# A change to a kernel

A Trainium2 kernel in raw Bass. Each change is traced through the code before it is run; then its result is given, and at the end why.

## The inputs

From the reference program:

~~~python
D_MODEL = 1024
BATCH = 1
SEQ = 512
DEPTH = 2
N_A_LAYERS = DEPTH // 2
N_B_LAYERS = DEPTH - N_A_LAYERS
HEAD_DIM = 64
EPS = 1e-6
ROPE_THETA = 10000.0
MLSTM_HEADS = 4
MLSTM_DV = (3 * D_MODEL // 4) // MLSTM_HEADS
MLSTM_DQK = MLSTM_DV // 2
MLSTM_QK_W = MLSTM_HEADS * MLSTM_DQK
MLSTM_V_W = MLSTM_HEADS * MLSTM_DV
MLSTM_CHUNK = 64
GATE_SOFTCAP = 15.0
M_INIT = -1e30
SWA_Q_HEADS = (3 * D_MODEL // 4) // HEAD_DIM
SWA_KV_HEADS = 4
SWA_Q_W = SWA_Q_HEADS * HEAD_DIM
SWA_KV_W = SWA_KV_HEADS * HEAD_DIM
SWA_WINDOW = 128
MEM_TOKENS = 256
MEM_HEADS = 4
MEM_HEAD_DIM = (D_MODEL // 4) // MEM_HEADS
MEM_W = MEM_HEADS * MEM_HEAD_DIM
A_IN_W = 2 * MLSTM_QK_W + 2 * MLSTM_V_W + 2 * MLSTM_HEADS + MEM_W
B_IN_W = SWA_Q_W + MEM_W
MIX_W = MLSTM_V_W + MEM_W
D_FF = ((8 * D_MODEL // 3 + 255) // 256) * 256
CHUNK = 64
Q_BLOCK = 128
N_MIXERS = 2
HEAD_DIM_2 = 128
N_MEM = 256
MEM_WIDTH = MEM_HEADS * HEAD_DIM_2
MIX_WIDTH = 2 * D_MODEL
CONV_WIDTH = MIX_WIDTH - MEM_WIDTH
def setup_inputs(seed=0):
    out = dict(first_inputs(seed))
    for name, value in second_inputs(seed + 1).items():
        if name != "x":
            out[name + "_2"] = value
    return out
def setup_inputs(seed=0):
    import zlib
    import numpy as np
    out = dict(_drawn_inputs(seed))
    spreads = {}
    factors = {'sinks_b': 6.921,
     'mem_ln_g_2': 7.032,
     'mem_ln_b_2': 8.0,
     'a_conv_b_2': 8.0,
     'a_ln_g_2': 6.067,
     'a_ln_b_2': 8.0,
     'a_post_b_2': 3.908,
     'b_w_mkv_2': 4.938,
     'b_post_b_2': 5.681}
    for name, (base, spread) in spreads.items():
        noise = np.random.default_rng([zlib.crc32(name.encode()), seed]).standard_normal(out[name].shape)
        drawn = base * np.exp(spread * noise) if base else spread * noise
        out[name] = __import__('jax').numpy.asarray(drawn.astype(out[name].dtype))
    for name, factor in factors.items():
        out[name] = (out[name] * factor).astype(out[name].dtype)
    return out
~~~

## The kernel

This version passes the check below. Parts that the changes do not touch are left out, as marked.

~~~python
import math
from contextlib import contextmanager
import numpy as np
import concourse.bass as bass
from concourse import mybir
F32 = mybir.dt.float32
F32R = mybir.dt.float32r
I32 = mybir.dt.int32
ALU = mybir.AluOpType
ACT = mybir.ActivationFunctionType
AX = mybir.AxisListType
ENG = mybir.EngineType
P = 128
D = 1024
KB = D // P
SEQ = 512
NT = SEQ // P
MEMT = 2
MEM = MEMT * P
EPS = 1e-6
LN_EPS = 1e-5
NEG = -1e30
UNIT = 2048
LH, LQK, LV = 4, 96, 192
# ... lines 25 to 30 left out
SH, SKV, HD = 12, 4, 64
DFF = 2816
FB = DFF // P
CONVW, TAPS = 1536, 31
CB = CONVW // P
AH = 12
IH, IHD = 8, 64
# ... lines 38 to 51 stand in the diff
K_ID, K_ONE = 0, 128
K_BLOCK = 256
K_TRI, K_SWA, K_CAUS, K_INV = K_BLOCK, K_BLOCK + 128, K_BLOCK + 384, K_BLOCK + 896
# ... lines 55 to 79 left out
class Signal:
# ... lines 81 to 84 left out
    def value(self, more=0):
        n = self.n + more
        return n if self.trip is None else self.trip + n
    def now(self, more=0):
        return self.sem, self.value(more)
    def mark(self, ins, by=1):
        ins.then_inc(self.sem, by)
        return self.expect(by)
# ... lines 93 to 96 left out
def loop(nc, trips, engines, per_trip):
    before = {s: s.n for s in Signal.every}
    with nc.Fori(0, trips, engines=engines) as i:
        for s, by in per_trip.items():
            s.trip = i * by
        yield i
    real = {s: s.n - before[s] for s in Signal.every if s.n != before[s]}
    assert real == {s: b for s, b in per_trip.items() if b}, {s.sem.name: b for s, b in real.items()}
    for s, by in per_trip.items():
        s.trip, s.n = None, before[s] + trips * by
def weave(*lists):
    at = [((i + 0.5) / len(steps), n, i) for n, steps in enumerate(lists) for i in range(len(steps))]
    for _, n, i in sorted(at):
        lists[n][i]()
def wait(engine, *tokens):
    for sem, value in tokens:
        if isinstance(value, int) and value <= 0:
            continue
        engine.wait_ge(sem, value)
# ... lines 116 to 122 left out
def build(nc, x_in, mem_in, mem2_in, pos_in, cols_in, rows_in, const_in, weights_in, out):
    pe, act, dve, pool, sp = nc.tensor, nc.scalar, nc.vector, nc.gpsimd, nc.sync
    Signal.every = []
    sig = lambda name: Signal(nc, name)
# ... lines 127 to 134 stand in the diff
    full = sig("group_full")
    free = [sig(f"bank{b}_read") for b in range(8)]
    A, V, G = sig("act_done"), sig("dve_done"), sig("pool_done")
    n_units = weights_in.shape[0]
    at = [16512]
    def place(name, shape, dtype=F32, offset=None):
        size = 4 * int(np.prod(shape[1:]))
        if offset is None:
            offset, at[0] = at[0], at[0] + (size + 31) // 32 * 32
        return nc.alloc_sbuf_tensor_at(name, shape, dtype, offset=offset)
    const = place("const", [P, N_CONST])
    cols = place("cols", [P, N_COLS])
    row_a = place("row_a", [P, D])
    row_b = place("row_b", [P, D])
# ... lines 149 to 154 stand in the diff
    XH = place("XH", [P, KB, SEQ], F32R)
    XL = place("XL", [P, KB, SEQ], F32R)
    RAW = [place(f"RAW{j}", [P, UNIT]) for j in range(2)]
    WH = [place(f"WH{j}", [P, UNIT], F32R) for j in range(2)]
    WL = [place(f"WL{j}", [P, UNIT], F32R) for j in range(2)]
    big = at[0]
    BIG = (229344 - big) // 32 * 32
    assert BIG >= 2 * FB * SEQ * 4, BIG
    S_buf = [place(f"S{j}", [P, SEQ], offset=x_base + 2048 * j) for j in range(4)]
# ... lines 164 to 166 left out
    scr = place("scr", [P, 2048], offset=x_base + 24576)
    mix_x = place("mix_x", [P, NT, D], offset=x_base)
    HH = place("HH", [P, FB, SEQ], F32R, offset=big)
    HL = place("HL", [P, FB, SEQ], F32R, offset=big + FB * SEQ * 4)
    xn = place("xn", [P, NT, D], offset=big + 73728)
    mix_b = place("mix_b", [P, NT, D], offset=big)
# ... lines 173 to 181 left out
    kv_tok = place("kv_tok", [P, NT, 2 * SKV * HD], offset=big + 16384)
    kT = place("kT", [P, 2, SEQ], offset=big + 24576)
    kT_swapped = place("kT_swapped", [P, 2, SEQ], offset=big + 28672)
    qT = place("qT", [P, KB, SEQ], offset=big + 45184)
# ... lines 186 to 193 stand in the diff
               place("conv_in_1", [P, CH, SEQ + PAD], offset=misc)]
    kv2 = [place("kv2_0", [P, 2048], offset=misc + 13056), place("kv2_1", [P, 2048], offset=misc + 12288)]
    S_mem = [place(f"Sm{j}", [P, MEM], offset=misc + 21248 + 1024 * j) for j in range(4)]
    T_mem = [place(f"Tm{j}", [P, MEM], offset=misc + 25344 + 1024 * j) for j in range(3)]
# ... lines 198 to 217 left out
    bank = [nc.alloc_psum_tensor(f"bank{b}", [P, SEQ], F32) for b in range(8)]
    ring = [0, 0]
    def product_bank():
        b = ring[0] % 4
        ring[0] += 1
        wait(pe, free[b].now())
        return b
    spare = [4, 4]
    def spare_bank():
        b = spare[0] + ring[1] % spare[1]
        ring[1] += 1
        wait(pe, free[b].now())
        return b
    ident = const[:, K_ID:K_ID + P]
# ... lines 232 to 238 stand in the diff
    t_pos = loaded.mark(sp.dma_start(pos[:, :], pos_in), 16)
    mem_tok = [place(f"mem_tok{m}", [P, MEMT, D], offset=big + 57344 + 8192 * m) for m in range(2)]
    for m, src in enumerate((mem_in, mem2_in)):
        loaded.mark(sp.dma_start(mem_tok[m][:, :, :], src[0].rearrange("(t p) d -> p t d", p=P)), 16)
# ... lines 243 to 246 left out
        rows_in[R_GATE:N_ROWS].rearrange("(a n) -> a n", a=1).partition_broadcast(P)), 16)
    def quiet():
        return [s.now() for s in (A, V, G, full, used, lo, *free)]
# ... lines 250 to 256 stand in the diff
        for j in range(2):
            sp.wait_ge(lo.sem, i * 2 + (j - 1))
            sp.dma_start(RAW[j][:, :], weights_in[i * 2 + j]).then_inc(raw[j].sem, 16)
    rest_by = [dve]
    def low_parts_on(engine):
        rest_by[0] = engine
        wait(engine, lo.now())
    def split_next():
# ... lines 265 to 267 left out
        wait(act, raw[j].expect(16), used.now())
# ... lines 269 to 272 left out
        pe.matmul(ps, ah, bh, start=first, stop=False)
        pe.matmul(ps, ah, bl, start=False, stop=False)
        return pe.matmul(ps, al, bh, start=False, stop=last)
    def unit_steps(n, epilogue, widths=(P, P), first=0):
        state, results, steps = {}, [], []
# ... lines 278 to 280 left out
        def block(c, w, at, kb):
# ... lines 282 to 285 left out
            mm = three_passes(bank[b][0:w, 0:n], WH[j][:, s], WL[j][:, s], XH[:, kb, first:first + n],
# ... lines 287 to 294 left out
        for c, w in enumerate(widths):
            steps += [lambda c=c, w=w, at=at, kb=kb: block(c, w, at, kb) for kb in range(KB)]
            at += w
        steps.append(end)
        return steps
# ... lines 300 to 308 stand in the diff
            wait(pe, (lo.sem, used.value(1)))
            if ready is not None:
                wait(pe, ready[ks[-1]])
            for t in range(tiles):
                if k0 == 0:
                    banks.append(product_bank())
                for kb in ks:
                    th, tl, k = tokens(kb)
                    tt = slice(first + t * P, first + (t + 1) * P)
                    s = slice((kb - k0) * n, (kb - k0 + 1) * n)
                    mm = three_passes(bank[banks[t]][:, 0:n], th[:, k, tt], tl[:, k, tt],
                                      WH[j][:, s], WL[j][:, s], kb == 0, kb == k_blocks - 1)
                if t == tiles - 1:
                    token = used.mark(mm)
                elif end:
                    token = full.mark(mm)
                if end:
                    results.append((banks[t], token))
# ... lines 327 to 332 stand in the diff
    def settle():
        dve.tensor_copy(small[:, 204:205], ident[:, 0:1])
    def inverse_root(v, eps):
        t = V.mark(dve.tensor_scalar(v, v, eps, None, ALU.add))
# ... lines 337 to 339 left out
    def rms_scale(src, tiles, ready, junk=None):
        wait(act, *ready)
        wait(dve, *ready)
        junk = junk or (scr[:, 0:D], scr[:, D:2 * D])
        for t in range(tiles):
            if t % 2:
                A.mark(act.activation(junk[0], src[:, t, :], ACT.Square, scale=1.0 / 32,
                                      accum_out=small[:, t:t + 1]))
            else:
                V.mark(dve.tensor_tensor_reduce(junk[1], src[:, t, :], src[:, t, :], 1.0 / D, 0.0,
                                                ALU.mult, ALU.add, small[:, t:t + 1]))
            wait(act, A.now())
            wait(dve, V.now())
        wait(dve, A.now())
        inverse_root(small[:, 0:tiles], EPS)
    def turn_split(src, tiles, ready, g=None, b=None, first=0):
        n = tiles * P
        wait(pe, *ready)
        for kb in range(KB):
            k = spare_bank()
            for t in range(tiles):
                mm = pe.transpose(bank[k][:, t * P:(t + 1) * P], src[:, t, kb * P:(kb + 1) * P], ident)
            token = full.mark(mm)
            ps = bank[k][:, 0:n]
            high, low = XH[:, kb, first:first + n], XL[:, kb, first:first + n]
            wait(act, token)
            wait(dve, token)
            if b is not None:
                plain = scr2[kb % 2][:, 0:n]
                wait(act, V.now())
                u = A.mark(act.activation(plain, ps, ACT.Identity, scale=col(g, kb), bias=col(b, kb)))
                wait(act, u)
                h = free[k].mark(act.activation(high, plain, ACT.Copy))
                wait(dve, h)
                V.mark(dve.tensor_tensor(low, plain, high.bitcast(F32), ALU.subtract))
            else:
                scale = 1.0 if g is None else col(g, kb)
                h = A.mark(act.activation(high, ps, ACT.Copy, scale=scale))
                wait(dve, h)
                free[k].mark(dve.scalar_tensor_tensor(out=low, in0=ps, scalar=scale, in1=high.bitcast(F32),
# ... lines 380 to 404 stand in the diff
        return {s: per[s.sem.name] for s in Signal.every if s.sem.name in per}
    def weights_per_trip(units, more):
        per = {hi: units, lo: units, used: units, raw[0]: 8 * units, raw[1]: 8 * units}
# ... lines 408 to 422 stand in the diff
            yield [(stage, step - d) for stage, d in reversed(list(zip(stages, delays))) if 0 <= step - d < count]
    def pipeline(jobs, stages, delays=(0, 2, 3, 4)):
        spare[:] = [0, 8]
        for step in staggered(len(jobs), stages, delays):
# ... lines 427 to 430 left out
    def turn_probabilities(i, width, ready):
        wait(pe, ready)
        k = spare_bank()
        for c in range(width // P):
            mm = pe.transpose(bank[k][:, c * P:(c + 1) * P], scratch[0][i % len(scratch[0])][:, c * P:(c + 1) * P], ident)
        token = full.mark(mm)
        wait(act, token)
        return free[k].mark(act.activation(scratch[1][i % len(scratch[1])][:, 0:width], bank[k][:, 0:width], ACT.Copy))
    def softmax(i, k, width, scale, token, mask=None, sink=None):
        S = scratch[0][i % len(scratch[0])][:, 0:width]
        ps = bank[k][:, 0:width]
# ... lines 442 to 459 left out
    def reciprocal_of_sum(i, ready, sink=False, width=0):
        wait(dve, ready)
        if sink:
            wait(dve, V.mark(dve.tensor_tensor(stat(2, i), stat(2, i), stat(3, i), ALU.add)))
        v = V.mark(dve.reciprocal(stat(4, i), stat(2, i)))
        if width:
            wait(dve, v)
            S = scratch[0][i % len(scratch[0])][:, 0:width]
            v = V.mark(dve.tensor_scalar(S, S, stat(4, i), None, ALU.mult))
        return v
    def memory_first(layer, qb, ready):
        wait(pe, *ready)
# ... lines 472 to 484 left out
        def values(i, job):
# ... lines 486 to 492 left out
            wait(dve, full.mark(mm), recip)
# ... lines 494 to 496 left out
    def memory_keys():
# ... lines 498 to 502 left out
        turn_split(m1, MEMT, [token], g=GC_MEM[0])
        turn_split(m1, MEMT, [], g=GC_MEM[1], first=MEM)
        def keys(dst):
            def epilogue(results):
                for c, (b, token) in enumerate(results):
                    wait(act, token)
                    free[b].mark(act.activation(dst(c), bank[b][:, 0:MEM], ACT.Copy))
            return epilogue
        for layer in range(2):
# ... lines 512 to 518 left out
        turn_split(m2, MEMT, [token], g=GC_LNG, b=GC_LNB)
        for layer in range(2):
# ... lines 521 to 524 left out
            wait(act, *bank_tokens())
            parked.mark(act.dma_start(mem_park[layer], kv[:, :]), 16)
    def fetch_memory(layer):
        wait(pool, parked.now(), *quiet())
        return pooled.mark(pool.dma_start(kv2[layer][:, :], mem_park[layer]), 16)
    def layer_norm_stats(src, t):
        for c in range(2):
            v = V.mark(dve.bn_stats(small[:, 108 + 12 * t + 6 * c:114 + 12 * t + 6 * c], src[:, 512 * c:512 * c + 512]))
        wait(dve, v)
        v = V.mark(dve.bn_aggr(small[:, 100 + 2 * t:102 + 2 * t], small[:, 108 + 12 * t:120 + 12 * t]))
        wait(dve, v)
        inverse_root(small[:, 101 + 2 * t:102 + 2 * t], LN_EPS)
    def mlstm():
        wait(dve, *bank_tokens())
# ... lines 539 to 557 left out
        wait(dve, full.mark(mm))
# ... lines 559 to 564 left out
        for h in range(LH):
            if h:
                wait(dve, full.now())
# ... lines 568 to 574 left out
        for h in range(2 * LH):
# ... lines 576 to 578 left out
            wait(act, full.mark(mm))
            free[k].mark(act.activation(qkT[0:LQK, h, :], bank[k][0:LQK, :], ACT.Copy,
                                        scale=1.0 if h < LH else LQK ** -0.5))
        for c in range(2):
# ... lines 583 to 586 left out
            wait(act, full.mark(mm))
            free[k].mark(act.activation(mqT[:, c, :], bank[k][:, :], ACT.Copy))
        wait(dve, *bank_tokens())
        wait(pe, *bank_tokens())
        jobs = [(t, h) for t in range(NT) for h in range(LH)]
        got = {}
        def scores(i, job):
# ... lines 594 to 599 left out
            wait(dve, full.now())
# ... lines 601 to 624 left out
        def values(i, job):
# ... lines 626 to 629 left out
            for s in range(t + 1):
                mm = pe.matmul(bank[k][:, 0:LV], scratch[1][i % len(scratch[1])][:, s * P:(s + 1) * P],
                               proj[:, s, COL_V + h * LV:COL_V + (h + 1) * LV], start=s == 0, stop=s == t)
            wait(act, full.mark(mm), recip)
            m = free[k].mark(act.activation(mixed[:, t, h * LV:(h + 1) * LV], bank[k][:, 0:LV], ACT.Copy,
                                            scale=stat(4, i)))
        pipeline(jobs, [scores, divide, turn, values])
        wait(act, *bank_tokens())
        for i, (t, h) in enumerate(jobs):
# ... lines 639 to 645 stand in the diff
            for h in range(LH):
                s = slice(h * LV, (h + 1) * LV)
                v = V.mark(dve.scalar_tensor_tensor(out=mixed[:, t, s], in0=mixed[:, t, s],
                                                    scalar=small[:, 64 + 4 * t + h:65 + 4 * t + h],
# ... lines 650 to 685 left out
    def rotate(buf, heads, ready):
        wait(dve, *ready)
# ... lines 688 to 704 left out
    def sliding():
        rotate(q_tok, SH, bank_tokens())
        wait(pe, V.now(), *bank_tokens())
        for src, blocks, dst in ((q_tok, KB, qT), (kv_tok, 2, kT)):
            for c in range(blocks):
# ... lines 710 to 712 left out
                wait(act, full.mark(mm))
                free[k].mark(act.activation(dst[:, c, :], bank[k][:, :], ACT.Copy))
        wait(pe, *bank_tokens())
        wait(dve, *bank_tokens())
# ... lines 717 to 722 left out
        def scores(i, job):
# ... lines 724 to 729 left out
            mm = pe.matmul(bank[k][:, 0:w], qT[r, h // 2, t * P:(t + 1) * P],
# ... lines 731 to 737 left out
        def values(i, job):
# ... lines 739 to 743 left out
            for c in range(n):
                mm = pe.matmul(bank[k][:, 0:HD], scratch[1][i % len(scratch[1])][:, c * P:(c + 1) * P],
                               kv_tok[:, t - n + 1 + c, 256 + (h // 3) * HD:256 + (h // 3 + 1) * HD],
                               start=c == 0, stop=c == n - 1)
            wait(dve, full.mark(mm), recip)
            free[k].mark(dve.tensor_scalar(mixed[:, t, h * HD:(h + 1) * HD], bank[k][:, 0:HD],
# ... lines 750 to 757 stand in the diff
            for j in range(2):
                def hidden(results):
                    (bg, tg), (bu, tu) = results
                    wait(act, tg, V.now())
                    a = free[bg].mark(act.activation(silu[j], bank[bg][:, :], ACT.Silu))
                    wait(dve, a, tu, A.now())
                    v = free[bu].mark(dve.tensor_tensor(silu[j], silu[j], bank[bu][:, :], ALU.mult))
                    wait(act, v)
                    a = A.mark(act.activation(HH[:, i * 2 + j, :], silu[j], ACT.Copy))
                    wait(dve, a)
# ... lines 768 to 787 stand in the diff
    row = load_row(row_a, R_MIXPOST[0])
    mlstm()
# ... lines 790 to 806 stand in the diff
            for j in range(2):
                unit_features(SEQ, epilogue_of(i * 2 + j))
    def to_feature(dst, first, func=ACT.Copy):
        def of(unit):
            def epilogue(results):
                for c, (b, token) in enumerate(results):
                    wait(act, token)
# ... lines 814 to 847 stand in the diff
            wait(pool, read[i - 4] if i >= 4 else full.now())
            got[i] = G.mark(pool.tensor_copy(q_ring[i % 4][:, :], job["query"]))
        def scores(i, job):
# ... lines 851 to 855 left out
            if job["bias"] is not None:
                S = S_ring[i % len(S_ring)][:, 0:w]
                wait(dve, token)
                wait(dve, job["bias"](S))
# ... lines 860 to 868 left out
        def values(i, job):
# ... lines 870 to 872 left out
            for c in range(n):
                mm = pe.matmul(bank[k][:, 0:P], job["value"](c), T_ring[i % len(T_ring)][:, c * P:(c + 1) * P],
                               start=c == 0, stop=c == n - 1)
            wait(act, full.mark(mm))
            free[k].mark(act.activation(job["out"], bank[k][:, 0:P], ACT.Copy))
        for step in staggered(len(jobs), [stage_query, scores, divide, turn, values], (0, 2, 4, 5, 6)):
# ... lines 879 to 888 left out
    def gate_units(i):
        return unit_steps(SEQ, to_feature(gate, 0, ACT.Silu)(i * 2)) + \
            unit_steps(SEQ, to_feature(gate, 0, ACT.Silu)(i * 2 + 1))
# ... lines 892 to 898 stand in the diff
    unit_features(SEQ, to_feature(Y, AH + 2)(0))
    wait(dve, *quiet())
    for half in conv_in:
        v = V.mark(dve.memset(half[:, :, 0:PAD], 0.0))
    def convolve(out, src, c, n):
        def pair(k):
            for tap in range(k, min(k + 2, TAPS)):
# ... lines 906 to 911 left out
                else:
                    wait(dve, V.now(-1))
                    V.mark(dve.scalar_tensor_tensor(out=acc, in0=src(tap), scalar=w, in1=acc,
                                                    op0=ALU.mult, op1=ALU.add))
        def both():
            wait(dve, V.now())
            V.mark(dve.tensor_tensor(out, out, odd_taps[:, 0:n], ALU.add))
            wait(dve, V.now())
        return [lambda k=k: pair(k) for k in range(0, TAPS, 2)] + [both]
    low_parts_on(pool)
    for half in range(2):
        with loop(nc, CH // 2, everyone, signals(PER_CONV)) as i:
            made = {}
            def glu(j):
                def epilogue(results):
                    (ba, ta), (bg, tg) = results
                    wait(act, tg)
                    a = free[bg].mark(act.activation(silu[j], bank[bg][:, :], ACT.Sigmoid))
                    wait(dve, a, ta)
                    made[j] = free[ba].mark(dve.tensor_tensor(conv_in[half][:, i * 2 + j, PAD:PAD + SEQ], silu[j],
                                                              bank[ba][:, :], ALU.mult))
# ... lines 933 to 940 left out
    wait(pe, *quiet())
    wait(act, V.now())
    wait(pool, *quiet())
    with loop(nc, NT, everyone, signals(PER_GATE3)) as i:
        whole = convolve(Y[:, i + CH, :], lambda k: conv_in[1][:, i, k:k + SEQ], i + CH, SEQ)
        quarters = []
        for j in range(2):
            quarters += convolve(Y[:, CB - 2 + j, bass.ds(i * P, P)],
                                 lambda k, j=j: conv_in[1][:, CH - 2 + j, bass.ds(i * P + k, P)], CB - 2 + j, P)
# ... lines 950 to 965 stand in the diff
        v = V.mark(dve.tensor_tensor(Y[:, c, :], Y[:, c, :], mean, ALU.subtract))
# ... lines 967 to 989 stand in the diff
        def epilogue(results):
            for (dst, w), (b, token) in zip(targets, results):
                wait(act, token)
                free[b].mark(act.activation(dst, bank[b][0:w, :], ACT.Copy))
# ... lines 994 to 998 left out
    wait(pe, *bank_tokens())
    wait(dve, *bank_tokens())
    k = spare_bank()
    for t in range(NT):
        mm = pe.transpose(bank[k][:, t * P:(t + 1) * P], dvT[:, t * P:(t + 1) * P], ident)
    wait(act, full.mark(mm))
    free[k].mark(act.activation(d_val[:, :, :], bank[k][:, :].rearrange("p (t d) -> p t d", t=NT), ACT.Copy))
    k = spare_bank()
    for t in range(NT):
        mm = pe.transpose(bank[k][:, t * IH:(t + 1) * IH], wiT[0:IH, t * P:(t + 1) * P], const[0:IH, K_ID:K_ID + IH])
    wait(dve, full.mark(mm))
# ... lines 1010 to 1012 left out
    for e in (pe, dve, act, pool):
        wait(e, *bank_tokens(), V.now())
# ... lines 1015 to 1053 left out
    for e in (pe, act, dve, pool):
        wait(e, *quiet())
    with loop(nc, AH // 3, everyone, signals(PER_GATE4)) as i:
        jobs = []
        memory = memory_jobs(i, 1)
        for g in range(3):
            h = i * 3 + g
            for t in range(NT):
                w = (t + 1) * P
                def bias(S, h=h, t=t, w=w):
# ... lines 1064 to 1067 left out
                jobs.append({"query": Y[:, h, t * P:(t + 1) * P], "keys": dkT[:, 0:w], "width": w, "bias": bias,
                             "value": lambda c: d_val[:, c, :], "out": Y[:, h, t * P:(t + 1) * P]})
            jobs.append(memory[g])
# ... lines 1071 to 1080 stand in the diff
        flat = block.reshape(P, -1)
        unit = np.zeros((P, UNIT), np.float32)
        unit[:, :flat.shape[1]] = flat
        units.append(unit)
    def rows_of(w):
        return w.reshape(-1, P, w.shape[1]).transpose(1, 0, 2)
    def token_chunks(w, n, per_unit=4):
        r = rows_of(w)
        for c in range(0, w.shape[1], n):
            for k in range(0, r.shape[1], per_unit):
                add(r[:, k:k + per_unit, c:c + n])
    def feature_blocks(w, pairs):
        r = rows_of(w)
        for p in pairs:
            both = np.zeros((P, KB, 256), np.float32)
            at = 0
            for c, n in p:
# ... lines 1098 to 1103 stand in the diff
        feature_blocks(a["w_mem_kv"][layer], run(0, 2))
        token_chunks(a["w_mem_kv"][layer][:, 256:], 256, per_unit=8)
    for w in (a["a_w_mkv_2"][0], a["b_w_mkv_2"][0]):
        feature_blocks(w, run(0, 4))
        token_chunks(w[:, 512:], 512)
    def first(layer):
# ... lines 1110 to 1117 left out
    token_chunks(a["w_kv"], 512)
    first(1)
    w = a["a_w_in_2"][0]
# ... lines 1121 to 1127 stand in the diff
    at_ki = at_qi + IH * IHD
    at_mq = at_ki + IHD + IH
    feature_blocks(w, [((at_ki, IHD), (at_ki + IHD, IH))])
    feature_blocks(w, run(at_qi, 4))
    feature_blocks(w, run(at_kv, 2))
# ... lines 1133 to 1139 stand in the diff
    from concourse.bass_utils import run_bass_kernel_spmd
    a = {k: np.asarray(v) for k, v in inputs.items()}
    def by_feature(v):
# ... lines 1143 to 1154 stand in the diff
        "positions": np.ascontiguousarray(a["positions"].reshape(NT, P).T),
        "cols": np.ascontiguousarray(cols), "rows": rows, "constants": constants(),
        "weights": pack_weights(a),
    }
    nc = bacc.Bacc("TRN2", target_bir_lowering=False, num_devices=1)
    args = [nc.dram_tensor(n, v.shape, mybir.dt.from_np(v.dtype), kind="ExternalInput").ap()
# ... lines 1161 to 1165 left out
~~~

## The check

Each version is built for the chip and then run in the instruction-level simulator with its race detector on. The run must end, and the outputs must be finite and agree with the reference within bounds. A version can fail by a data race, a semaphore race, a deadlock, NaN or inf, wrong values, a read of memory that it has not written, or a refusal by the build. The simulator fills memory that was never written with NaN and refuses most reads of bytes that still belong to an earlier tile.

## Change 1, to the kernel above

~~~diff
--- before.py
+++ after.py
@@ -38,14 +38,15 @@
 TOPK = SEQ // 4
 MIXB = 2048 // P
 ALPHA = 4.0 ** 0.25
-GC_MIX, GC_FFN, GC_KV, GC_MEM, GC_LNG, GC_LNB = (0, 8), (16, 24), 32, (40, 48), 56, 64
-GC_TAP = 72
+GC_MEM, GC_LNG, GC_LNB = (0, 8), 16, 24
+GC_TAP = 32
 GC_CB = GC_TAP + CB * TAPS
 GC_CG, GC_CBETA = GC_CB + CB, GC_CB + 2 * CB
 N_COLS = GC_CB + 3 * CB
 R_MIXPOST, R_FFNPOST = (0, 2048), (1024, 3072)
 R_APG, R_APB, R_BPG, R_BPB = 4096, 5120, 6144, 7168
-R_MLSTM = 8192
+R_MIXPRE, R_FFNPRE, R_KV = (8192, 9216), (10240, 11264), 12288
+R_MLSTM = 13312
 R_GATE = R_MLSTM + LH * LV
 R_SINK = R_GATE + 2 * LH
 N_ROWS = R_SINK + SH
@@ -127,8 +128,9 @@
     loaded = sig("loaded")
     parked = sig("parked")
     mem_park = nc.dram_tensor("mem_park", (2, P, 2048), F32, kind="Internal").ap()
+    stored = sig("stored")
     pooled = sig("pool_loads")
-    rows = sig("rows")
+    in_row_a, in_row_b = sig("in_row_a"), sig("in_row_b")
     raw = [sig("raw_even"), sig("raw_odd")]
     hi, lo = sig("split_hi"), sig("split_lo")
     used = sig("unit_used")
@@ -149,6 +151,9 @@
     small = place("small", [P, 256])
     rotary = place("rotary", [P, 2, NT, 32])
     minus_half = small[:, 240:256]
+    rms_eps, ln_eps = small[:, 224:228], small[:, 228:232]
+    mix_squares, mix_root = small[:, 80:88], small[:, 88:92]
+    x_root = small[:, 0:4]
     small_rows = place("small_rows", [P, 32])
     x_res = place("x_res", [P, NT, D])
     x_base = at[0]
@@ -186,8 +191,11 @@
     Y = place("Y", [P, MIXB, SEQ], offset=big)
     gate = place("gate", [P, MIXB, SEQ], offset=big + 32768)
     YH = place("YH", [P, KB, SEQ], F32R, offset=big + 32768)
-    YL = place("YL", [P, KB, SEQ], F32R, offset=big + 49152)
     misc = big + 65536
+    YL = place("YL", [P, KB, SEQ], F32R, offset=misc)
+    squared = [place(f"squared{j}", [P, SEQ], offset=misc + 16384 + 2048 * j) for j in range(4)]
+    mean = place("mean", [P, SEQ], offset=misc + 24576)[:, :]
+    dev = place("dev", [P, SEQ], offset=misc + 26624)[:, :]
     PAD = TAPS - 1
     CH = CB // 2
     conv_in = [place("conv_in_0", [P, CH, SEQ + PAD], offset=big + 32768),
@@ -232,7 +240,9 @@
     ones = const[:, K_ONE:K_ONE + P]
     def col(base, k):
         return cols[:, base + k:base + k + 1]
-    wait(pool, G.mark(pool.memset(minus_half, -0.5)))
+    G.mark(pool.memset(minus_half, -0.5))
+    G.mark(pool.memset(rms_eps, EPS))
+    wait(pool, G.mark(pool.memset(ln_eps, LN_EPS)))
     loaded.mark(sp.dma_start(const[:, 0:K_END_1], const_in[:, 0:K_END_1]), 16)
     loaded.mark(sp.dma_start(cols[:, :], cols_in), 16)
     pos = place("pos", [P, NT], I32, offset=x_base)
@@ -250,7 +260,7 @@
     def load_row(dst, start, n=D):
         wait(pool, *quiet())
         src = rows_in[start:start + n].rearrange("(a n) -> a n", a=1).partition_broadcast(P)
-        return rows.mark(pool.dma_start(dst[:, 0:n], src), 16)
+        return (in_row_a if dst is row_a else in_row_b).mark(pool.dma_start(dst[:, 0:n], src), 16)
     for j in range(2):
         sp.dma_start(RAW[j][:, :], weights_in[j]).then_inc(raw[j].sem, 16)
     with nc.Fori(1, n_units // 2, engines=[ENG.SP]) as i:
@@ -300,9 +310,9 @@
     def unit_features(n, epilogue, widths=(P, P), first=0):
         for step in unit_steps(n, epilogue, widths, first):
             step()
-    def chunk_tokens(n, k_blocks, tiles, tokens, epilogue, per_unit=4, first=0, ready=None):
+    def chunk_steps(n, k_blocks, tiles, tokens, epilogue, per_unit=4, first=0, ready=None):
         banks, results = [], []
-        for k0 in range(0, k_blocks, per_unit):
+        def unit(k0):
             ks = range(k0, min(k0 + per_unit, k_blocks))
             end = ks[-1] == k_blocks - 1
             j = used.n % 2
@@ -327,6 +337,10 @@
             if end:
                 epilogue(results)
             split_next()
+        return [lambda k0=k0: unit(k0) for k0 in range(0, k_blocks, per_unit)]
+    def chunk_tokens(*args, **more):
+        for step in chunk_steps(*args, **more):
+            step()
     from_x = lambda kb: (XH, XL, kb)
     from_y = lambda kb: (XH, XL, kb) if kb < KB else (YH, YL, kb - KB)
     from_h = lambda kb: (HH, HL, kb)
@@ -380,25 +394,81 @@
                                                       op0=ALU.mult, op1=ALU.subtract))
         wait(pe, V.now(), *[f.now() for f in free[4:]])
     scr2 = [place(f"scr2_{j}", [P, MEM], offset=big + 53248 + 1024 * j) for j in range(2)]
-    def rms_turn(src, g, ready):
-        rms_scale(src, NT, ready)
-        for t in range(NT):
-            token = V.mark(dve.tensor_scalar(xn[:, t, :], src[:, t, :], small[:, t:t + 1], None, ALU.mult))
-        turn_split(xn, NT, [token], g=g)
-    def post_norm_add(mix, ready, row):
-        rms_scale(mix, NT, ready)
-        wait(dve, row)
-        for t in range(NT):
-            token = V.mark(dve.scalar_tensor_tensor(out=mix[:, t, :], in0=mix[:, t, :], scalar=small[:, t:t + 1],
-                                                    in1=row_a[:, :], op0=ALU.mult, op1=ALU.mult))
-            wait(dve, token)
-            token = V.mark(dve.tensor_tensor(x_res[:, t, :], x_res[:, t, :], mix[:, t, :], ALU.add))
-        return token
-    def copy_out(dst):
+    def root_on_pool(v, eps, ready):
+        wait(pool, *ready)
+        wait(pool, G.mark(pool.tensor_tensor(v, v, eps[:, 0:v.shape[-1]], ALU.add)))
+        return G.mark(pool.tensor_tensor(v, v, minus_half[:, 0:v.shape[-1]], ALU.pow))
+    def turn_tile(src, t, ready):
+        wait(pe, ready)
+        banks = []
+        for half in range(2):
+            k = spare_bank()
+            for q in range(4):
+                kb = 4 * half + q
+                mm = pe.transpose(bank[k][:, q * P:(q + 1) * P], src[:, t, kb * P:(kb + 1) * P], ident)
+            banks.append((k, full.mark(mm)))
+        return banks
+    def parts_of_tile(t, banks):
+        for half, (k, token) in enumerate(banks):
+            ps = bank[k][:, :].rearrange("p (q n) -> p q n", q=4)
+            high = XH[:, 4 * half:4 * half + 4, t * P:(t + 1) * P]
+            low = XL[:, 4 * half:4 * half + 4, t * P:(t + 1) * P]
+            wait(act, token)
+            h = A.mark(act.activation(high, ps, ACT.Copy))
+            wait(dve, h)
+            free[k].mark(dve.tensor_tensor(low, ps, high.bitcast(F32), ALU.subtract))
+    def norm_and_turn(mix=None, row=None, pre=None, squares=True):
+        for e in (act, dve, pool):
+            wait(e, *quiet())
+        added, turned = {}, {}
+        if mix is not None:
+            two = mix_squares.rearrange("p (t c) -> p t c", c=2)
+            total = G.mark(pool.tensor_tensor(mix_root, two[:, :, 0], two[:, :, 1], ALU.add))
+            wait(dve, root_on_pool(mix_root, rms_eps, [total]), row)
+            for t in range(NT):
+                added[t] = V.mark(dve.scalar_tensor_tensor(out=mix_b[:, t, :], in0=mix[:, t, :],
+                                                           scalar=mix_root[:, t:t + 1], in1=row_a[:, :],
+                                                           op0=ALU.mult, op1=ALU.mult))
+            wait(act, added[NT - 1])
+        def add(t):
+            if mix is None:
+                return
+            engine, done = (dve, V) if t == 0 else (pool, G)
+            wait(engine, added[t])
+            added[t] = done.mark(engine.tensor_tensor(x_res[:, t, :], x_res[:, t, :], mix_b[:, t, :], ALU.add))
+        def scale_and_turn(t):
+            before = [added[t]] if mix is not None else []
+            if pre is None:
+                turned[t] = turn_tile(x_res, t, before[0])
+                return
+            root = x_root[:, t:t + 1]
+            if squares:
+                wait(act, *before)
+                a = A.mark(act.activation(xn[:, t, :], x_res[:, t, :], ACT.Square, scale=1.0 / 32, accum_out=root))
+                wait(dve, root_on_pool(root, rms_eps, [a]))
+            wait(dve, pre)
+            v = V.mark(dve.scalar_tensor_tensor(out=xn[:, t, :], in0=x_res[:, t, :], scalar=root,
+                                                in1=row_b[:, :], op0=ALU.mult, op1=ALU.mult))
+            turned[t] = turn_tile(xn, t, v)
+        for step in range(NT + 2):
+            if step < NT:
+                add(step)
+            if 0 <= step - 1 < NT:
+                scale_and_turn(step - 1)
+            if 0 <= step - 2:
+                parts_of_tile(step - 2, turned[step - 2])
+        wait(pe, *[f.now() for f in free[4:]])
+    def copy_out(dst, sums=None):
         def epilogue(results):
             for t, (b, token) in enumerate(results):
                 wait(act, token)
-                free[b].mark(act.activation(dst(t), bank[b][:, 0:dst(t).shape[-1]], ACT.Copy))
+                ps = bank[b][:, 0:dst(t).shape[-1]]
+                copied = act.activation(dst(t), ps, ACT.Copy)
+                if sums is None:
+                    free[b].mark(copied)
+                else:
+                    wait(act, A.mark(copied))
+                    free[b].mark(act.activation(ps, ps, ACT.Square, scale=1.0 / 32, accum_out=sums(t)))
         return epilogue
     compute = [ENG.PE, ENG.Activation, ENG.DVE]
     def signals(per):
@@ -408,15 +478,12 @@
         for s, by in more.items():
             per[s] = per.get(s, 0) + by
         return per
-    def chunks(count, n, k_blocks, tokens, dst, per_unit=4, rolled=True, ready=None):
-        units = -(-k_blocks // per_unit)
-        if rolled:
-            with loop(nc, count, compute, weights_per_trip(
-                    units, {full: NT - 1, free[0]: 1, free[1]: 1, free[2]: 1, free[3]: 1})) as i:
-                chunk_tokens(n, k_blocks, NT, tokens, copy_out(lambda t: dst(t, i * n)), per_unit, ready=ready)
-        else:
-            for i in range(count):
-                chunk_tokens(n, k_blocks, NT, tokens, copy_out(lambda t: dst(t, i * n)), per_unit, ready=ready)
+    def chunks(count, n, k_blocks, tokens, dst, sums=None):
+        per = {full: NT - 1, free[0]: 1, free[1]: 1, free[2]: 1, free[3]: 1, A: NT if sums else 0}
+        with loop(nc, count, compute, weights_per_trip(-(-k_blocks // 4), per)) as i:
+            chunk_tokens(n, k_blocks, NT, tokens,
+                         copy_out(lambda t: dst(t, i * n), sums and (lambda t: sums(t, i))))
+    squares_of_mix = lambda t, chunk: mix_squares[:, bass.ds(chunk + 2 * t, 1)]
     bank_tokens = lambda: [f.now() for f in free]
     def staggered(count, stages, delays):
         for step in range(count + delays[-1]):
@@ -639,7 +706,7 @@
             a = A.mark(act.activation(scr[:, 512:512 + LV], mixed[:, t, h * LV:(h + 1) * LV], ACT.Square,
                                       scale=LV ** -0.5, accum_out=small[:, 64 + i:65 + i]))
             wait(act, a)
-        wait(dve, a, rows.now())
+        wait(dve, a, in_row_b.now())
         inverse_root(small[:, 64:80], EPS)
         for t in range(NT):
             a = A.mark(act.activation(proj[:, t, COL_O:COL_O + 768], proj[:, t, COL_O:COL_O + 768], ACT.Sigmoid))
@@ -750,8 +817,7 @@
                                            stat(4, i), None, ALU.mult))
         pipeline(jobs, [scores, divide, turn, values])
     silu = [row_b[:, 0:512], row_b[:, 512:1024]]
-    def feed_forward(layer):
-        rms_turn(x_res, GC_FFN[layer], [V.now()])
+    def feed_forward(layer, next_row):
         row = load_row(row_a, R_FFNPOST[layer])
         per = weights_per_trip(2, {A: 2, V: 2, full: 2, free[0]: 1, free[1]: 1, free[2]: 1, free[3]: 1})
         with loop(nc, FB // 2, compute, per) as i:
@@ -768,20 +834,22 @@
                     V.mark(dve.tensor_tensor(HL[:, i * 2 + j, :], silu[j],
                                              HH[:, i * 2 + j, :].bitcast(F32), ALU.subtract))
                 unit_features(SEQ, hidden)
+        pre = next_row and load_row(row_b, next_row)
         wait(pe, V.now(), A.now())
-        chunks(2, 512, FB, from_h, lambda t, c: mix_x[:, t, bass.ds(c, 512)])
-        return post_norm_add(mix_x, bank_tokens(), row)
+        chunks(2, 512, FB, from_h, lambda t, c: mix_x[:, t, bass.ds(c, 512)], squares_of_mix)
+        norm_and_turn(mix_x, row, pre)
     def out_first(layer, row):
         turn_split(mixed, NT, [V.now(), A.now(), *bank_tokens()])
-        chunks(2, 512, KB, from_x, lambda t, c: mix_b[:, t, bass.ds(c, 512)])
-        return post_norm_add(mix_b, bank_tokens(), row)
+        pre = load_row(row_b, R_FFNPRE[layer])
+        chunks(2, 512, KB, from_x, lambda t, c: mix_b[:, t, bass.ds(c, 512)], squares_of_mix)
+        norm_and_turn(mix_b, row, pre)
     split_next()
     split_next()
     for e in (pe, act, dve):
         wait(e, t_loaded, t_rows)
     rotary_tables()
     memory_keys()
-    rms_turn(x_res, GC_MIX[0], [V.now(), A.now()])
+    norm_and_turn(pre=load_row(row_b, R_MIXPRE[0]))
     wait(act, parked.now())
     chunks(6, A_CHUNK, KB, from_x, lambda t, c: proj[:, t, bass.ds(c, A_CHUNK)])
     load_row(row_b, R_MLSTM, LH * LV)
@@ -790,17 +858,17 @@
     wait(act, V.now())
     memory_first(0, lambda c: mqT[:, c, :], bank_tokens())
     out_first(0, row)
-    feed_forward(0)
-    rms_turn(x_res, GC_KV, [V.now()])
+    feed_forward(0, R_KV)
+    pre = load_row(row_b, R_MIXPRE[1])
     chunk_tokens(512, KB, NT, from_x, copy_out(lambda t: kv_tok[:, t, :]))
     rotate(kv_tok, SKV, bank_tokens())
-    rms_turn(x_res, GC_MIX[1], [V.now()])
+    norm_and_turn(pre=pre, squares=False)
     chunks(2, 512, KB, from_x, lambda t, c: q_tok[:, t, bass.ds(c, 512)])
     row = load_row(row_a, R_MIXPOST[1])
     sliding()
     memory_first(1, lambda c: qT[:, 6 + c, :], bank_tokens())
     out_first(1, row)
-    feed_forward(1)
+    feed_forward(1, None)
     def feature_units(units, epilogue_of, more, pairs=True):
         per = weights_per_trip(2, {full: 2, free[0]: 1, free[1]: 1, free[2]: 1, free[3]: 1, **more})
         with loop(nc, units // 2, compute, per) as i:
@@ -814,34 +882,55 @@
                     free[b].mark(act.activation(dst[:, unit * 2 + (first + c), :], bank[b][:, :], func))
             return epilogue
         return of
-    def second_out(last, g_row, b_row):
-        wait(dve, *quiet())
-        ready = {}
-        for c in range(MIXB):
-            v = V.mark(dve.tensor_tensor(Y[:, c, :], Y[:, c, :], gate[:, c, :], ALU.mult))
-            ready[c] = v
-        for c in range(MIXB):
-            h, l, k = (XH, XL, c) if c < KB else (YH, YL, c - KB)
-            wait(act, ready[c] if c < KB else ready[MIXB - 1])
-            a = A.mark(act.activation(h[:, k, :], Y[:, c, :], ACT.Copy))
-            wait(dve, a)
-            ready[c] = V.mark(dve.tensor_tensor(l[:, k, :], Y[:, c, :], h[:, k, :].bitcast(F32), ALU.subtract))
-        load_row(row_a, g_row)
-        row = load_row(row_b, b_row)
-        chunks(2, 512, MIXB, from_y, lambda t, c: mix_b[:, t, bass.ds(c, 512)] if not isinstance(c, int)
-               else mix_b[:, t, c:c + 512], rolled=not last, ready=ready)
-        wait(dve, *bank_tokens(), row)
+    order = [*range(AH, MIXB), *range(AH)]
+    ready = {}
+    def gated(p):
+        c = order[p]
+        v = V.mark(dve.tensor_tensor(Y[:, c, :], Y[:, c, :], gate[:, c, :], ALU.mult))
+        wait(act, v)
+        h, _, k = from_y(p)
+        ready[p] = A.mark(act.activation(h[:, k, :], Y[:, c, :], ACT.Copy))
+    def low_part(p):
+        h, l, k = from_y(p)
+        wait(dve, ready[p])
+        ready[p] = V.mark(dve.tensor_tensor(l[:, k, :], Y[:, order[p], :], h[:, k, :].bitcast(F32), ALU.subtract))
+    def out_chunk(c):
+        def epilogue(results):
+            for t, (b, token) in enumerate(results):
+                x = x_res[:, t, c * 512:(c + 1) * 512]
+                wait(dve, token)
+                v = free[b].mark(dve.scalar_tensor_tensor(out=x, in0=x, scalar=ALPHA, in1=bank[b][:, :],
+                                                          op0=ALU.mult, op1=ALU.add))
+                wait(dve, v)
+                V.mark(dve.bn_stats(small[:, 108 + 12 * t + 6 * c:114 + 12 * t + 6 * c], x))
+        return chunk_steps(512, MIXB, NT, from_y, epilogue, ready=ready)
+    def second_norm(gain_and_bias, store):
+        wait(dve, V.now())
         for t in range(NT):
-            v = V.mark(dve.scalar_tensor_tensor(out=x_res[:, t, :], in0=x_res[:, t, :], scalar=ALPHA,
-                                                in1=mix_b[:, t, :], op0=ALU.mult, op1=ALU.add))
+            v = V.mark(dve.bn_aggr(small[:, 100 + 2 * t:102 + 2 * t], small[:, 108 + 12 * t:120 + 12 * t]))
+        spread = small[:, 100:108].rearrange("p (t s) -> p t s", s=2)[:, :, 1]
+        wait(dve, root_on_pool(spread, ln_eps, [v]), *gain_and_bias)
+        turned = {}
+        def finish(t):
+            x = x_res[:, t, :]
+            v = V.mark(dve.tensor_scalar(x, x, small[:, 100 + 2 * t:101 + 2 * t], small[:, 101 + 2 * t:102 + 2 * t],
+                                         ALU.subtract, ALU.mult))
             wait(dve, v)
-            layer_norm_stats(x_res[:, t, :], t)
-            v = V.mark(dve.tensor_scalar(x_res[:, t, :], x_res[:, t, :], small[:, 100 + 2 * t:101 + 2 * t],
-                                         small[:, 101 + 2 * t:102 + 2 * t], ALU.subtract, ALU.mult))
-            wait(dve, v)
-            v = V.mark(dve.tensor_tensor(x_res[:, t, :], x_res[:, t, :], row_a[:, :], ALU.mult))
-            wait(dve, v)
-            v = V.mark(dve.tensor_tensor(x_res[:, t, :], x_res[:, t, :], row_b[:, :], ALU.add))
+            v = V.mark(dve.tensor_tensor(x, x, row_a[:, :], ALU.mult))
+            engine, done = (pool, G) if t % 2 else (dve, V)
+            wait(engine, v)
+            return done.mark(engine.tensor_tensor(x, x, row_b[:, :], ALU.add))
+        if store:
+            for t in range(NT):
+                wait(act, finish(t))
+                stored.mark(act.dma_start(out[0, t * P:(t + 1) * P, :], x_res[:, t, :]), 16)
+            return
+        for step in range(NT + 1):
+            if step < NT:
+                turned[step] = turn_tile(x_res, step, finish(step))
+            if step:
+                parts_of_tile(step - 1, turned[step - 1])
+        wait(pe, *[f.now() for f in free[4:]])
     def staged_jobs(jobs, q_ring, S_ring, T_ring):
         got, read, steps = {}, {}, []
         def stage_query(i, job):
@@ -892,7 +981,6 @@
     everyone = [ENG.PE, ENG.Activation, ENG.DVE, ENG.Pool]
     t_kv = fetch_memory(0)
     t_const = pooled.mark(pool.dma_start(const[:, K_BLOCK:N_CONST], const_in[:, K_END_1:]), 16)
-    turn_split(x_res, NT, quiet())
     for e in (pe, act, dve):
         wait(e, t_const)
     unit_features(SEQ, to_feature(Y, AH)(0))
@@ -950,16 +1038,21 @@
         weave(gate_units(i), staged_jobs(memory_jobs(i, 0), q_now, S_mem, T_mem), whole + quarters)
     low_parts_on(dve)
     scratch[:] = [S_buf, T_buf]
-    mean, dev = scr[:, 0:SEQ], scr[:, SEQ:2 * SEQ]
-    wait(pe, V.now())
-    wait(dve, *quiet())
-    wait(act, *quiet())
+    for e in (pe, dve, act):
+        wait(e, *quiet())
+    gain_and_bias = load_row(row_a, R_APG), load_row(row_b, R_APB)
+    for p in range(4):
+        gated(p)
+    for p in range(4):
+        low_part(p)
     k = spare_bank()
     for c in range(CB):
         mm = pe.matmul(bank[k][:, :], ones, Y[:, c, :], start=c == 0, stop=c == CB - 1)
     wait(dve, full.mark(mm))
     v = free[k].mark(dve.tensor_scalar(mean, bank[k][:, :], 1.0 / CONVW, None, ALU.mult))
     wait(dve, v)
+    chunk = out_chunk(0)
+    chunk[0]()
     k = spare_bank()
     squares = {}
     for c in range(CB):
@@ -967,23 +1060,31 @@
         wait(act, v)
         if c >= 4:
             wait(act, squares[c - 4])
-        a = A.mark(act.activation(S_buf[c % 4][:, :], Y[:, c, :], ACT.Square))
+        a = A.mark(act.activation(squared[c % 4][:, :], Y[:, c, :], ACT.Square))
         wait(pe, a)
-        squares[c] = full.mark(pe.matmul(bank[k][:, :], ones, S_buf[c % 4][:, :], start=c == 0, stop=c == CB - 1))
+        squares[c] = full.mark(pe.matmul(bank[k][:, :], ones, squared[c % 4][:, :], start=c == 0, stop=c == CB - 1))
     wait(dve, squares[CB - 1])
     v = free[k].mark(dve.tensor_scalar(dev, bank[k][:, :], 1.0 / CONVW, LN_EPS, ALU.mult, ALU.add))
     wait(act, v)
     a = A.mark(act.activation(dev, dev, ACT.Sqrt))
     wait(dve, a)
     v = V.mark(dve.reciprocal(dev, dev))
-    wait(dve, v, A.now())
-    for c in range(CB):
-        v = V.mark(dve.tensor_tensor(Y[:, c, :], Y[:, c, :], dev, ALU.mult))
-        wait(act, v)
-        A.mark(act.activation(Y[:, c, :], Y[:, c, :], ACT.Silu, scale=col(GC_CG, c), bias=col(GC_CBETA, c)))
-    second_out(False, R_APG, R_APB)
+    wait(dve, v)
+    smooth = {}
+    def normalized(p):
+        c = order[p]
+        wait(act, V.mark(dve.tensor_tensor(Y[:, c, :], Y[:, c, :], dev, ALU.mult)))
+        smooth[p] = A.mark(act.activation(Y[:, c, :], Y[:, c, :], ACT.Silu, scale=col(GC_CG, c), bias=col(GC_CBETA, c)))
+    def gated_after(p):
+        wait(dve, smooth[p])
+        gated(p)
+    for step in staggered(CB, [normalized, gated_after, low_part], (0, 2, 3)):
+        for stage, i in step:
+            stage(MIXB - CB + i)
+    for step in chunk[1:] + out_chunk(1):
+        step()
+    second_norm(gain_and_bias, False)
     t_kv = fetch_memory(1)
-    turn_split(x_res, NT, quiet())
     for e in (pe, act, dve):
         wait(e, t_kv)
     def into(targets):
@@ -1071,10 +1172,16 @@
         jobs.append(memory[3])
         weave(gate_units(i), staged_jobs(jobs, q_dsa, S_dsa, T_dsa))
     scratch[:] = [S_buf, T_buf]
-    second_out(True, R_BPG, R_BPB)
-    wait(act, V.now())
-    stored = sig("stored")
-    wait(act, stored.mark(act.dma_start(out[0].rearrange("(t p) d -> p t d", p=P), x_res[:, :, :]), 16))
+    gain_and_bias = load_row(row_a, R_BPG), load_row(row_b, R_BPB)
+    for e in (dve, act):
+        wait(e, *quiet())
+    for step in staggered(MIXB, [gated, low_part], (0, 1)):
+        for stage, p in step:
+            stage(p)
+    for step in out_chunk(0) + out_chunk(1):
+        step()
+    second_norm(gain_and_bias, True)
+    wait(act, stored.now())
 def pack_weights(a):
     units = []
     def add(block):
@@ -1098,6 +1205,8 @@
                 both[:, :, at:at + n] = r[:, :, c:c + n]
                 at += n
             add(both)
+    def memory_first(w):
+        return np.concatenate([w[AH * P:], w[:AH * P]])
     def run(start, blocks):
         return [((start + 2 * P * i, P), (start + 2 * P * i + P, P)) for i in range(blocks // 2)]
     for layer in range(2):
@@ -1121,7 +1230,7 @@
     feature_blocks(w, run(2 * CONVW, 4))
     feature_blocks(w, [((j * P, P), (CONVW + j * P, P)) for j in range(CB)])
     feature_blocks(w, run(2 * CONVW + 512, MIXB))
-    token_chunks(a["a_w_out_2"][0], 512)
+    token_chunks(memory_first(a["a_w_out_2"][0]), 512)
     w = a["b_w_in_2"][0]
     at_kv = AH * P
     at_qi = at_kv + 2 * P
@@ -1133,7 +1242,7 @@
     feature_blocks(w, run(at_mq, 4))
     feature_blocks(w, run(0, AH))
     feature_blocks(w, run(at_mq + 512, MIXB))
-    token_chunks(a["b_w_out_2"][0], 512)
+    token_chunks(memory_first(a["b_w_out_2"][0]), 512)
     return np.stack(units)
 def kernel(**inputs):
     from concourse import bacc
@@ -1143,12 +1252,12 @@
         return v.reshape(-1, P).T
     taps = a["a_conv_w_2"][0].reshape(TAPS, CB, P).transpose(2, 1, 0).reshape(P, CB * TAPS)
     cols = np.concatenate(
-        [by_feature(v) for v in (a["g_mix_pre"][0], a["g_mix_pre"][1], a["g_ffn_pre"][0], a["g_ffn_pre"][1],
-                                 a["g_kv"], a["g_mem"][0], a["g_mem"][1], a["mem_ln_g_2"], a["mem_ln_b_2"])]
+        [by_feature(v) for v in (a["g_mem"][0], a["g_mem"][1], a["mem_ln_g_2"], a["mem_ln_b_2"])]
         + [taps] + [by_feature(v) for v in (a["a_conv_b_2"][0], a["a_ln_g_2"][0], a["a_ln_b_2"][0])], axis=1)
     rows = np.concatenate(
         [a["g_mix_post"][0], a["g_ffn_post"][0], a["g_mix_post"][1], a["g_ffn_post"][1],
          a["a_post_g_2"][0], a["a_post_b_2"][0], a["b_post_g_2"][0], a["b_post_b_2"][0],
+         a["g_mix_pre"][0], a["g_mix_pre"][1], a["g_ffn_pre"][0], a["g_ffn_pre"][1], a["g_kv"],
          a["g_mlstm_out"][0], a["b_gates_a"][0], a["sinks_b"][0]])
     arrays = {
         "x": a["x"], "mem": a["mem"], "mem_2": a["mem_2"],
~~~

### Trace

1. Hunks in order.
- Gain constants move from `cols` to `rows`: `GC_*` shrink, `R_MIXPRE, R_FFNPRE, R_KV` are added, `R_MLSTM` becomes 13312.
- `rows` splits into `in_row_a`, `in_row_b`; `stored` is declared early.
- `small` gains `rms_eps` 224:228, `ln_eps` 228:232, `mix_squares` 80:88, `mix_root` 88:92, `x_root` 0:4.
- `YL` moves to `misc`; `squared`, `mean`, `dev` are placed.
- Pool memsets are added; `load_row` picks a semaphore.
- `chunk_tokens` becomes a list of steps.
- `rms_turn` and `post_norm_add` become `norm_and_turn`; `copy_out` gains sums; `chunks` counts `A`.
- `mlstm` waits on `in_row_b`; callers change.
- `second_out` becomes `gated`, `low_part`, `out_chunk`, `second_norm`; two `turn_split(x_res, ...)` go.
- The convolution tail interleaves with the out product; the store goes by tile.
- Out weights are packed memory rows first; `cols` and `rows` are rebuilt.

2. Tables. Rows: four vectors end at 4095, four at 8191, then mix pre 8192 and 9216, ffn pre 10240 and 11264, `g_kv` 12288, mlstm 13312. Cols: mem 0 and 8, ln 16 and 24, taps 32. All match.

3. Do row loads race? `feed_forward` loads `row_b` after the silu loop. `wait(pool, *quiet())` holds `V`, `A` and every `free`, so the readers of silu are finished. The next silu write has `wait(act, tg, V.now())`, after the dve reads of the gain. Each `in_row_b` load is met by a dve wait before a later load passes `V`, so no two loads are in flight on one semaphore.

4. Sums in `chunks`. Trip 0 writes columns 0, 2, 4, 6, trip 1 writes 1, 3, 5, 7; `"p (t c)"` with c=2 reads them in that order. Four `A` marks per trip equal `A: NT`. Square in place in PSUM is fp32 by ScalarE, legal by the Trainium skill's PSUM page, and `free[b]` is marked only after it. Scale 1/32 squared is 1/1024. Without sums `A` counts 0, and the assertion drops zeros.

5. `norm_and_turn` by hand, feed-forward case. `mix_x` covers `XH` (both 16384 bytes at `x_base`). Could `parts_of_tile` overwrite `mix_x` unread? `wait(act, added[NT - 1])` closes it for act, and dve there writes only `XL`, which starts past `mix_x`. `mix_b` covers `HH` and `xn` covers the tail of `HL`; all three engines wait on `quiet()`, which holds `used` and `full`. Tile 0 is added on dve, 1 to 3 on pool, each after `added[t]`. Act waits for that token, pool forms the root after `a`, dve waits for the root, PE for `v`. Steps on act: Square(1), then parts(0), which needs only tile 0; no cycle appears.

6. Banks. Two spare banks per tile: tile 0 takes two of 4..7, tile 1 the others, tile 2 waits on `free` marked by parts(0), emitted a step earlier. DVE reads the bank only after `wait(dve, h)`, so ACT and DVE do not collide. The end waits `free[4:]`, marked by the last low part after its high part, so PE sees whole `XH` and `XL`. The reset of `spare` after `pipeline` lies in left-out lines.

7. Is `x_root` stale with `squares=False`? `feed_forward(0, R_KV)` formed it on the final `x_res`; between lie `chunk_tokens` and `rotate`, and no printed line there writes columns 0:4. Left-out lines of `rotate` are not visible. Likewise whether left-out code uses 224:232 is not visible.

8. Removed `turn_split(x_res)` in phase two: `feed_forward(1, None)` turns raw `x_res` because `pre` is None, and `second_norm(False)` turns it for the last mixer. `Y[12]`, the first write, starts at big+24576, past `mix_b`'s 16384; the pool adds precede the PE turns in any case.

9. Space. `dev` ends at misc+28672 = big+94208. Before `big`: 16512, cols 440×4 = 1760, rows 8192, small 1024, rotary 1024, small_rows 128, x_res 16384, X 32768, weights 49152: 126944 plus `const`. With `dev` as the end, the limit leaves 8192 bytes for `const`; K_INV is column 1152, 4608 bytes. `N_CONST` is in a left-out line, so the total is not formed exactly, but by that count 896 columns remain.

10. Convolution tail. `order` is 12..15 then 0..11, and `memory_first(w)` puts rows 1536.. first, so block p pairs with channel `order[p]`. `YH` covers gate blocks 0..7. At p=8 it writes slot 0, whose gate was read at p=4; at p=15 slot 7, read at p=11; act waits for `v` of its own p. `YL` at misc..+16384 covers `conv_in_1` and part of `kv2`, finished by `quiet()`; `squared` starts at +16384, `mean` at +24576.

11. `chunk[0]()` needs `ready[3]`, a dve token after all four low parts. Banks 0..3 then stay open while mean and square products use spare banks: no shared bank. The removed `A.now()` before the `dev` products: `wait(dve, a)` on the Sqrt comes after every Square on ScalarE, whose queue the Trainium skill's PSUM page calls strict FIFO. `normalized` p=4..15 gives c=0..11; `gated_after` waits `smooth[p]`.

12. `out_chunk`: one PSUM input per dve instruction, stats after `wait(dve, v)`. Does `bn_aggr` run early? `wait(dve, V.now())` closes it. `spread` is four strided columns against `ln_eps` and `minus_half` of width 4. Pool adds on odd tiles wait `v`, itself after dve's wait for both rows. Writing `XH` again: act's token follows PE transposes issued after the out matmuls, which complete in program order. `second_norm(True)` issues each store after `finish(t)` and ends on 64.

13. No fault is found. The riskiest access is `YH` written over `gate` during gating, closed by `wait(act, v)` and the four-block lead. What remains open are unseen lines: the reset of `spare`, other users of `small` columns 0:4 and 224:232, and the const width. The forecast is a pass.

Verdict before the run: it passes the check (chance of passing: 82 in 100).

### Result

The version passed the check.

## Why change 1 passed

A near version failed with a semaphore race:

~~~text
SemaphoreRace: DVE (I-3943) waits for semaphore $104 rows >= 80, which can be met by Pool (I-3192) (incremented it to 80) and also by Pool (I-3436) (incremented it to 96): on hardware the wait may pass after either.
~~~

From that version to this one:

~~~diff
--- before.py
+++ after.py
@@ -131,5 +131,5 @@
     stored = sig("stored")
     pooled = sig("pool_loads")
-    rows = sig("rows")
+    in_row_a, in_row_b = sig("in_row_a"), sig("in_row_b")
     raw = [sig("raw_even"), sig("raw_odd")]
     hi, lo = sig("split_hi"), sig("split_lo")
@@ -261,5 +261,5 @@
         wait(pool, *quiet())
         src = rows_in[start:start + n].rearrange("(a n) -> a n", a=1).partition_broadcast(P)
-        return rows.mark(pool.dma_start(dst[:, 0:n], src), 16)
+        return (in_row_a if dst is row_a else in_row_b).mark(pool.dma_start(dst[:, 0:n], src), 16)
     for j in range(2):
         sp.dma_start(RAW[j][:, :], weights_in[j]).then_inc(raw[j].sem, 16)
@@ -707,5 +707,5 @@
                                       scale=LV ** -0.5, accum_out=small[:, 64 + i:65 + i]))
             wait(act, a)
-        wait(dve, a, rows.now())
+        wait(dve, a, in_row_b.now())
         inverse_root(small[:, 64:80], EPS)
         for t in range(NT):
@@ -905,10 +905,10 @@
                 V.mark(dve.bn_stats(small[:, 108 + 12 * t + 6 * c:114 + 12 * t + 6 * c], x))
         return chunk_steps(512, MIXB, NT, from_y, epilogue, ready=ready)
-    def second_norm(row, store):
+    def second_norm(gain_and_bias, store):
         wait(dve, V.now())
         for t in range(NT):
             v = V.mark(dve.bn_aggr(small[:, 100 + 2 * t:102 + 2 * t], small[:, 108 + 12 * t:120 + 12 * t]))
         spread = small[:, 100:108].rearrange("p (t s) -> p t s", s=2)[:, :, 1]
-        wait(dve, root_on_pool(spread, ln_eps, [v]), row)
+        wait(dve, root_on_pool(spread, ln_eps, [v]), *gain_and_bias)
         turned = {}
         def finish(t):
@@ -1041,6 +1041,5 @@
     for e in (pe, dve, act):
         wait(e, *quiet())
-    load_row(row_a, R_APG)
-    row = load_row(row_b, R_APB)
+    gain_and_bias = load_row(row_a, R_APG), load_row(row_b, R_APB)
     for p in range(4):
         gated(p)
@@ -1085,5 +1084,5 @@
     for step in chunk[1:] + out_chunk(1):
         step()
-    second_norm(row, False)
+    second_norm(gain_and_bias, False)
     t_kv = fetch_memory(1)
     for e in (pe, act, dve):
@@ -1174,6 +1173,5 @@
         weave(gate_units(i), staged_jobs(jobs, q_dsa, S_dsa, T_dsa))
     scratch[:] = [S_buf, T_buf]
-    load_row(row_a, R_BPG)
-    row = load_row(row_b, R_BPB)
+    gain_and_bias = load_row(row_a, R_BPG), load_row(row_b, R_BPB)
     for e in (dve, act):
         wait(e, *quiet())
@@ -1183,5 +1181,5 @@
     for step in out_chunk(0) + out_chunk(1):
         step()
-    second_norm(row, True)
+    second_norm(gain_and_bias, True)
     wait(act, stored.now())
 def pack_weights(a):
~~~

The easiest place to break is `feed_forward`. It issues `load_row(row_a, R_FFNPOST[layer])`, later `load_row(row_b, next_row)`, and only then, in `norm_and_turn`, makes dve wait for the first token. `load_row` waits on `quiet()`, which holds no row semaphore, so the second load may start with the first unconfirmed.

The near version put both on `rows`. By the printed calls, R_MIXPRE[0], R_MLSTM, R_MIXPOST[0], R_FFNPRE[0] and R_FFNPOST[0] are the first five loads, so 80 is likely R_FFNPOST[0] and 96 R_KV. I-3943 is then likely the wait in `wait(dve, root_on_pool(mix_root, rms_eps, [total]), row)`. The message names the instructions, not the loads.

The rule is the message's: a wait must not be satisfiable by an increment that it did not count, unless that increment is ordered after the wait or after the increments that it counted. The Trainium skill's DMA page gives the chip side: two DMAs in flight on one semaphore can fill each other's count. Not run on a chip.

`return (in_row_a if dst is row_a else in_row_b).mark(...)` separates the two loads. Within each semaphore, dve waits for one load and marks `V` after that wait before the next load passes `quiet()`; the `R_MLSTM` load, issued before `mlstm()`, is covered by `wait(dve, a, in_row_b.now())` inside it.

The trace in hindsight. The forecast was right. Step 3 decided it, though only in part: it showed that no two `in_row_b` loads are in flight together, but did not count `in_row_a` or say that a `row_a` and a `row_b` load can overlap, which is what the split protects.

Step 11 is false in "stay open while mean and square products use spare banks": the mean product is issued and read before `chunk[0]()`, so only the square products run while that chunk is open.

Steps 6, 7 and 9 left open the reset of `spare`, other users of `small` and `N_CONST`, all in left-out lines. The pass shows no checker failure from them; it says nothing about a chip.

To carry over. When a change lets a second row load start before the first load's wait, count the shared semaphore at that wait: if it counts only the first load and both loads' increments can reach it, give each its own semaphore, let the wait count both, or hold the second load until that wait has passed or the first load's increments have all arrived.
